# A change to a kernel

A Trainium2 kernel in raw Bass. Each change is traced through the code before it is run; then its result is given, and at the end why.

## The inputs

From the reference program:

~~~python
D_MODEL = 1024
BATCH = 1
SEQ = 256
DEPTH = 1
RET_HEADS = 4
RET_QK_DIM = 128
RET_V_DIM = 256
RET_CHUNK = 128
RET_QK_W = RET_HEADS * RET_QK_DIM
RET_V_W = RET_HEADS * RET_V_DIM
NA_HEADS = 8
NA_HEAD_DIM = 64
NA_W = NA_HEADS * NA_HEAD_DIM
GRID_W = 64
NA_WIN_ROWS = 8
NA_WIN_COLS = 16
NA_Q_BLOCK_COLS = 16
NA_K_BLOCK_COLS = 32
NA_REL_ROWS = 2 * NA_WIN_ROWS - 1
NA_REL_COLS = 2 * NA_WIN_COLS - 1
D_FF = 2816
RMS_EPS = 1e-6
ROPE_BASE = 10000.0
NEG_INF = -1e30
MIX_SPLITS = (RET_QK_W, RET_QK_W, RET_V_W, RET_V_W, NA_W, NA_W, NA_W, D_MODEL, D_MODEL)
MIX_IN_W = sum(MIX_SPLITS)
DEPTH_2 = 2
N_MIXERS = 2
N_MOBA_LAYERS = (DEPTH_2 + 1) // 2
N_DIFF_LAYERS = DEPTH_2 // 2
MOBA_HEAD_DIM = 64
MOBA_HEADS = D_MODEL // MOBA_HEAD_DIM
MOBA_BLOCK = 256
MOBA_TOPK = 3
MOBA_Q_CHUNK = 16
DIFF_HEAD_DIM = 64
DIFF_HEADS = D_MODEL // (2 * DIFF_HEAD_DIM)
DIFF_Q_BLOCK = 128
D_FF_2 = 4 * D_MODEL
ROPE_THETA = 500000.0
MOBA_ROT = MOBA_HEAD_DIM // 4
LN_EPS = 1e-5
def setup_inputs(seed=0):
    out = dict(first_inputs(seed))
    for name, value in second_inputs(seed + 1).items():
        if name != "x":
            out[name + "_2"] = value
    return out
def setup_inputs(seed=0):
    import zlib
    import numpy as np
    out = dict(_drawn_inputs(seed))
    spreads = {}
    factors = {'na_rel_bias': 8.0,
     'ffn2_post_norm': 3.357,
     'diff_lam_q1_2': 5.783,
     'diff_lam_k1_2': 4.168,
     'diff_lam_k2_2': 3.695,
     'diff_subln_g_2': 8.0}
    for name, (base, spread) in spreads.items():
        noise = np.random.default_rng([zlib.crc32(name.encode()), seed]).standard_normal(out[name].shape)
        drawn = base * np.exp(spread * noise) if base else spread * noise
        out[name] = __import__('jax').numpy.asarray(drawn.astype(out[name].dtype))
    for name, factor in factors.items():
        out[name] = (out[name] * factor).astype(out[name].dtype)
    return out
~~~

## The kernel

This version passes the check below. Parts that the changes do not touch are left out, as marked.

~~~python
from contextlib import ExitStack
import math
import numpy as np
import concourse.bass as bass
from concourse import mybir
ALU = mybir.AluOpType
ACT = mybir.ActivationFunctionType
AX = mybir.AxisListType
F32 = mybir.dt.float32
F32R = mybir.dt.float32r
U32 = mybir.dt.uint32
I32 = mybir.dt.int32
P = 128
SEQ = 256
NT = SEQ // P
D = 1024
KD = D // P
BANK = 512
# ... lines 19 to 128 left out
def two_blocks_kernel(nc, d, out):
    with ExitStack() as ctx:
# ... lines 131 to 133 left out
            return ctx.enter_context(nc.semaphore(name))
        def at(name, shape, offset):
            return nc.alloc_sbuf_tensor_at(name, shape, F32R, offset=offset)
        w_base = (nc.sbuf_base + 31) // 32 * 32
        w_raw = sb("w_raw", [P, RING, UNIT])
        lo_w = at("lo_w", [P, RING, UNIT], w_base)
        hi_w = sb("hi_w", [P, RING, UNIT], F32R)
        x = sb("x", [P, NT, D])
        xT_both = sb("xT", [P, KD, 2, SEQ], F32R)
        xT_hi, xT_lo = xT_both[:, :, 0, :], xT_both[:, :, 1, :]
        hT_hi = sb("hT_hi", [P, 4, SEQ], F32R)
        hT_lo = sb("hT_lo", [P, 4, SEQ], F32R)
        aux = sb("aux", [P, 4096])
        piece_acc = sb("piece_acc", [P, 2, BANK])
        piece_sums = sb("piece_sums", [P, 16 * N_PIECE])
        area_base = (nc.sbuf_base + 31) // 32 * 32
        area = sb("area", [P, 13824])
        hT2_hi = at("hT2_hi", [P, 4, SEQ], area_base + 4 * 8192)
        hT2_lo = at("hT2_lo", [P, 4, SEQ], area_base + 4 * 9216)
        ident = sb("ident", [P, P])
        quad = sb("quad", [P, P])
        table_in = sb("table_in", [P, 8])
        ln_eps = sb("ln_eps", [P, 1])
        root = sb("root", [P, NT])
        half_var = sb("half_var", [P, NT])
        vec_cols = sb("vec_cols", [P, 96])
        adab_cols = sb("adab_cols", [P, 96])
        mod_cols = sb("mod_cols", [P, 96])
        c_act = sb("c_act", [P, KD])
        aff_a = sb("aff_a", [P, 4, KD])
        aff_b = sb("aff_b", [P, 4, KD])
        decay = sb("decay", [P, 2 * RET_H])
        dk = sb("dk", [P, 6, 2 * RET_H])
        lam = sb("lam", [P, 4])
        subln = sb("subln", [P, P])
        na_mask = sb("na_mask", [P, GRID])
        sq = sb("sq", [P, NT, 2])
        rstd = sb("rstd", [P, NT])
        sq_x = sb("sq_x", [P, NT])
        rstd_x = sb("rstd_x", [P, NT])
        newton = sb("newton", [P, 4, 4 * NT])
        moments = sb("moments", [P, NT, 2])
        head_sq = sb("head_sq", [P, 4, NT])
        head_rstd = sb("head_rstd", [P, 4 * NT])
        head_eps = sb("head_eps", [P, 4, NT])
        head_root = sb("head_root", [P, 2, 2 * NT])
        shift = sb("shift", [P, NT])
        top = sb("top", [P, 2, 2, NT])
        total = sb("total", [P, 4, 4])
        inv = sb("inv", [P, 4])
        bst = sb("bst", [P, NT, 2, 6])
        last = sb("last", [P, 8])
        rel_dram = nc.dram_tensor("rel_scratch", (REL_USED * NA_H, GRID * P), F32, kind="Internal").ap()
        head_dram = nc.dram_tensor("head_scratch", (10, 32, 32, P), F32, kind="Internal").ap()
        na_dram = nc.dram_tensor("na_scratch", (NA_SENT, 16, 32, P), F32, kind="Internal").ap()
        p_dram = nc.dram_tensor("weights_scratch", (P_SENT, 24, 32, P), F32, kind="Internal").ap()
        mod_dram = nc.dram_tensor("mod_scratch", (96, P), F32, kind="Internal").ap()
        ps = ctx.enter_context(nc.psum_tensor("ps", [P, 8 * BANK], F32))
        def bank(b, n=1):
            return ps[:, b * BANK:(b + n) * BANK]
        def part(off, n, t=None):
            v = area[:, off:off + n]
            return v if t is None else v.rearrange("p (t n) -> p t n", t=t)
        act_s = part(0, NT * MLP_B, NT)
        hid = part(1024, NT * MLP_B, NT)
        zt = part(2048, NT * D, NT)
# ... lines 200 to 206 stand in the diff
        nv = part(6144, 1024, NT)
        y_nat = part(7168, 2048, NT)
        silu_rg = [part(0, 1024, NT), part(1024, 1024, NT)]
        stage = [part(7168, 1024, NT), part(8192, 1024, NT)]
        bias = [part(10240, 512, NT), part(10752, 512, NT)]
        scr = [part(11264 + 512 * i, 512) for i in range(5)]
        ret_probs, decays = scr[0:2], scr[2:4]
        decay_tmp = scr[4]
        na_scores, na_probs = scr[0], scr[1:3]
        na_probsT = [part(2048 + 512 * h, 512) for h in range(4)] + scr[3:5] + [part(9216 + 512 * h, 512) for h in range(2)]
        na_turned_P = [aux[:, 3072 + 512 * i:3584 + 512 * i] for i in range(2)]
        late_queries, late_turned = [part(0, 1024), part(1024, 1024)], [part(8192, 1024), part(3072, 1024)]
        q2T = [v.rearrange("p (t c n) -> p c t n", c=4, t=NT) for v in late_queries]
        moba_k2T = [part(2048, 1024, 4), part(3072, 1024, 4)]
        diff_k2T = [aux[:, 3072:4096].rearrange("p (c n) -> p c n", c=4), moba_k2T[1]]
        v2 = part(4096, 2048, NT)
        stage2 = [part(6144, 1024, NT), part(7168, 1024, NT)]
        o2 = part(8192, 2048, NT)
        probs = [part(10240, 768), part(11008, 768)]
        moba_probsT = part(11776, 768)
        moba_sent = [part(9216, 768), aux[:, 3072:3840], part(8192, 768), part(9216, 768)]
        probs_w, diff_probsT = part(11776, 384), part(12160, 384)
        rope2_t = [part(12544 + 128 * i, 128, NT) for i in range(4)]
        causal = part(13056, 3 * P)
        rot2 = part(13440, 4 * 8 * ROT).rearrange("p (c t n) -> p c t n", c=2, t=NT)
        vec_rows, later_rows, adab_rows = area[0:32, 0:P], area[0:64, 4608:4608 + P], area[0:96, 4608 + P:4608 + 2 * P]
        rel = area[0:REL_USED * NA_H, 11264 - P:11264]
        mod_rows = piece_acc[0:96, 0, 0:P]
        row_a, row_g, row_b = (aux[:, i * D:(i + 1) * D] for i in range(3))
        ffn_hT = [(hT_hi, hT_lo, 0), (hT_hi, hT_lo, 2), (hT2_hi, hT2_lo, 0)]
        mlp_hT = [(hT_hi, hT_lo, 0), (hT2_hi, hT2_lo, 0)]
        turned_hT = [(hT_hi, hT_lo, 0), (hT_hi, hT_lo, 2), (hT2_hi, hT2_lo, 0), (hT2_hi, hT2_lo, 2)]
        turned_lo, turned_sum, turned_sq = part(0, 512, 2), part(512, 512, 2), part(1024, 512, 2)
        relu_t = [aux[:, 1024 + 512 * i:1536 + 512 * i] for i in range(2)]
        rot1 = aux[:, 2048:2304].rearrange("p (c t n) -> p c t n", c=2, t=NT)
        rope1_t = [aux[:, 2304 + 256 * i:2560 + 256 * i] for i in range(4)]
        row_ffn = part(12288, D)
        lam_in, lam_prod = part(4096, 4 * HD, 4), part(4096 + 4 * HD, HD)
        ada_mlp = part(4096, 2 * UNIT)
        squares_of = aux[:, 3584:4096].rearrange("p (t n) -> p t n", t=NT)
        quarter_f32 = [aux[:, 3072:3584], aux[:, 3584:4096]]
        sq_dump = part(0, 4 * BANK, 4)
        head_squares = piece_acc[:, 1, :].rearrange("p (t n) -> p t n", t=NT)
        w_landed = [sem(f"w_landed{i}") for i in range(RING)]
        w_hi, w_lo, w_used = sem("w_hi"), sem("w_lo"), sem("w_used")
        act_done, hid_done = sem("act_done"), sem("hid_done")
        hidT, hidT_hi, hidT_lo = sem("hidT"), sem("hidT_hi"), sem("hidT_lo")
        up_low, up_sum, up_sq = sem("up_low"), sem("up_sum"), sem("up_squared")
        turned_hi_done, turned_lo_done = sem("turned_hi"), sem("turned_lo")
        part_done = sem("part_done")
        sq_done = sem("sq_done")
        shift_done = sem("shift_done")
        x_quarter, z_quarter = sem("x_quarter"), sem("z_quarter")
        xT_done, xT_out, xT_lo_done = sem("xT_done"), sem("xT_out"), sem("xT_lo_done")
        var_done, root_done = sem("var_done"), sem("root_done")
        xT_pair, xT_lo_pair = sem("xT_pair"), sem("xT_lo_pair")
        z_half, xT_half = sem("z_half"), sem("xT_half")
        third_part_taken = sem("third_part_taken")
        xT_hi_pair, xT_hi_done = sem("xT_hi_pair"), sem("xT_hi_done")
        norm_in, norm_root = sem("norm_in"), sem("norm_root")
        chunksT = sem("chunksT")
        ch_act, ch_lo = sem("ch_act"), sem("ch_lo")
        x_new = sem("x_new")
        xsq_done, rstd_x_done = sem("xsq_done"), sem("rstd_x_done")
        proj_out = sem("proj_out")
        rot_done, headT, headT_out = sem("rot_done"), sem("headT"), sem("headT_out")
        head_turned, head_saved, head_landed = sem("head_turned"), sem("head_saved"), sem("head_landed")
# ... lines 274 to 499 left out
        def _(pe):
# ... lines 501 to 835 left out
            def ret_scores(h):
                pe.wait_ge(head_landed, 2 * 16)
# ... lines 838 to 856 left out
            def na_scores_of(pair):
                pe.wait_ge(head_landed, 4 * 16)
# ... lines 859 to 1080 left out
        def _(act):
# ... lines 1082 to 1272 left out
                split_hi(u0 + 31)
                turned_hi(N_TURN - 1)
                split_hi(u0 + 32)
                if u0 == U_MLP1:
                    split_hi(u0 + 33)
                    split_hi(u0 + 34)
            act.dma_start(ident[:, :], d["ident"]).then_inc(ld_ident, 16)
            act.dma_start(vec_rows[0:KD, :], d["ffn1_pre_norm"].rearrange("o (k p) -> (o k) p", p=P)).then_inc(ld_gain, 16)
            act.wait_ge(table_zero, 2)
            act.activation(table_in[:, 1:2], table_in[:, 0:1], ACT.Copy)
            f1 = vec_cols[:, C_F1:C_F1 + KD]
            act.wait_ge(vec_out, 1)
            act.wait_ge(xT_done, 1)
            for c in (2, 3):
                src = ps[:, first_chunk(c):first_chunk(c) + P]
                act.activation(xT_hi[:, c, tile(0)], src, ACT.Copy, scale=f1[:, c:c + 1]).then_inc(first_x_hi, 1)
            act.wait_ge(first_landed, 32)
            for k in range(2):
                cols = slice(k * BANK, (k + 1) * BANK)
                act.activation(hi_w[:, 0, cols], w_raw[:, 0, cols], ACT.Copy).then_inc(first_hi, 1)
            act.wait_ge(w_landed[0], 32)
            for k, done in ((2, first_hi), (3, w_hi)):
                cols = slice(k * BANK, (k + 1) * BANK)
                act.activation(hi_w[:, 0, cols], w_raw[:, 0, cols], ACT.Copy).then_inc(done, 1)
            quarter_out(0, 0, 1, f1)
            quarter_out(0, 1, 1, f1)
            act.wait_ge(w_landed[ring_slot(1)], landed(1))
            for k in range(2):
                cols = slice(k * BANK, (k + 1) * BANK)
                act.activation(hi_w[:, 1, cols], w_raw[:, 1, cols], ACT.Copy).then_inc(first_hi, 1)
            act.activation(hi_w[:, 1, UNIT // 2:UNIT], w_raw[:, 1, UNIT // 2:UNIT], ACT.Copy).then_inc(w_hi, 1)
            split_hi(2)
            for t in range(NT):
                x_squares(-1, t)
            for u in range(3, AHEAD):
                split_hi(u)
            act.wait_ge(vec_out, 2)
            act.activation(c_act[:, :], vec_cols[:, C_C:C_C + KD], ACT.Silu).then_inc(c_done, 1)
            swiglu(U_FFN1, B_FFN1, 1, small_vectors)
            after_rms(S_FFN1, U_MIX, vec_cols[:, C_MIX:C_MIX + KD])
            def mix_out(b):
                name, j = MIX_BLOCKS[b]
                act.wait_ge(w_used, U_MIX + 2 * b + 2)
                if b == 0:
                    act.wait_ge(rstd_x_done, 2)
                if b in (2, 3):
                    act.wait_ge(head_turned, b - 1)
                if name == "rg" and j == 0:
                    act.wait_ge(ret_s, RET_H)
                if name == "gr":
                    act.wait_ge(gated, 2)
                if name == "gn":
                    act.wait_ge(ret_y, RET_H)
                    act.wait_ge(at_o, 4)
                func = {"rg": ACT.Silu, "gr": ACT.Sigmoid, "gn": ACT.Sigmoid}.get(name, ACT.Copy)
                col = slice(j * BANK, (j + 1) * BANK)
                for t in range(NT):
                    dst = {"rq": stage[0][:, t, :], "rk": stage[1][:, t, :], "nq": stage[0][:, t, :],
                           "nk": stage[1][:, t, :], "rv": v_nat[:, t, col], "nv": nv[:, t, :],
                           "rg": silu_rg[j][:, t, :], "gr": g_ret[:, t, col], "gn": g_na[:, t, col]}[name]
                    ins = act.activation(dst, bank(4 + 2 * (b % 2) + t), func, scale=rstd_x[:, t:t + 1])
                ins.then_inc(proj_out, 1)
            u = U_MIX
            for slot in range(2 * N_MIX):
                if slot % 2 == 0 and slot >= 2:
                    mix_out(slot // 2 - 1)
# ... lines 1339 to 1345 stand in the diff
                    act.wait_ge(ret_y, h + 1)
                    act.wait_ge(ret_sq, h)
                    if h >= 2:
                        act.wait_ge(ret_out, h - 1)
                    for t in range(NT):
                        off = (2 + h % 2) * BANK + t * RET_DV
                        ins = act.activation(squares_of[:, t, :], ps[:, off:off + RET_DV], ACT.Square,
                                             accum_out=head_sq[:, h % 2, t:t + 1])
                    ins.then_inc(ret_sq, 1)
                if slot in (5, 6, 10, 11):
                    h = (5, 6, 10, 11).index(slot)
                    act.wait_ge(exponent_done, h + 1)
                    act.activation(decays[h % 2], decays[h % 2], ACT.Exp).then_inc(decay_done, 1)
                if 0 <= slot - 15 < NA_H:
                    h = slot - 15
                    act.wait_ge(at_m, h + 1)
                    if h >= 2:
                        act.wait_ge(na_turned, h - 1)
                    for t in range(NT):
                        ins = act.activation(na_probs[h % 2][:, t * SEQ:(t + 1) * SEQ], na_scores[:, t * SEQ:(t + 1) * SEQ],
                                             ACT.Exp, scale=-1.0, bias=top[:, 0, 0, t:t + 1],
                                             accum_out=total[:, h % 2, t:t + 1])
                    ins.then_inc(at_e, 1)
                for pair in {21: (0,), 23: (1,), 25: (2, 3)}.get(slot, ()):
                    off = NA_BANK[pair] * BANK
                    act.wait_ge(at_o, 2 * pair + 2)
                    act.activation(hT_hi[:, pair, :], ps[:, off:off + SEQ], ACT.Copy).then_inc(ch_act, 1)
                split_hi(u + slot + AHEAD)
            mix_out(N_MIX - 1)
            for j in range(2):
# ... lines 1376 to 1382 stand in the diff
                split_hi(u + slot + AHEAD)
            chunk_his(CH_MERGED, 4, lambda k: 6 * BANK + k * SEQ, hT_hi, 0)
            for slot in range(2 * N_MIX + 5, 2 * N_MIX + 7):
                split_hi(u + slot + AHEAD)
            chunk_his(CH_MERGED + 4, 4, lambda k: k * SEQ, xT_hi, 4)
            split_hi(U_FFN2 + 1)
            after_rms(S_MIX, U_FFN2, vec_cols[:, C_F2:C_F2 + KD])
            swiglu(U_FFN2, B_FFN2, 3)
            after_rms(S_FFN2, U_MOBA, aff_a[:, 0, :], aff_b[:, 0, :])
            def attention(u0, pb, hb, ab, ch_o, diff):
                tb = ab - P_SENT - NA_SENT
                k2T = diff_k2T if diff else moba_k2T
                def project_out(b):
                    name, j = QKV_BLOCKS[b]
                    n = 2 * j + (name == "k")
                    act.wait_ge(w_used, u0 + 2 * b + 2)
                    if n == 2 and name == "q":
                        act.wait_ge(head_turned, 6 + hb // 2 + 1)
                    if n == 3 and name == "k":
                        act.wait_ge(headT, hb // 2 + 1)
                    for t in range(NT):
                        dst = v2[:, t, j * BANK:(j + 1) * BANK] if name == "v" else stage2[n % 2][:, t, :]
                        ins = act.activation(dst, bank(4 + 2 * (b % 2) + t), ACT.Copy)
                    ins.then_inc(proj_out, 1)
                def weights_out(c):
                    act.wait_ge(at_t, tb + c + 1)
                    if not diff and c == P_SENT:
                        act.wait_ge(p_saved, 64 * P_SENT)
                    act.wait_ge(at_o, ab + c)
                    n = 3 * P if diff else 6 * P
                    dst = diff_probsT if diff else moba_probsT
                    act.activation(dst[:, 0:n], ps[:, 2 * BANK:2 * BANK + n], ACT.Copy).then_inc(at_p, 1)
                def exps(c):
                    act.wait_ge(at_m, ab + c + 1)
                    if diff and c >= 4:
                        act.wait_ge(at_w, c - 3)
                    elif not diff and c >= 4:
                        act.wait_ge(at_shares, c - 3)
                    for e in range(2):
                        for t, cols in enumerate([slice(0, P), slice(P, 3 * P)]):
                            pr = probs[c % 2][:, e * 3 * P:(e + 1) * 3 * P][:, cols]
                            ins = act.activation(pr, pr, ACT.Exp, scale=-1.0, bias=top[:, c % 2, e, t:t + 1],
                                                 accum_out=total[:, c % 4, 2 * e + t:2 * e + t + 1])
                    ins.then_inc(at_e, 1)
                def squares(c):
                    act.wait_ge(at_o, ab + c + 1)
                    act.wait_ge(at_sq, c)
                    act.wait_ge(at_out, c)
                    for t in range(NT):
                        off = 3 * BANK + SEQ + t * P
                        ins = act.activation(head_squares[:, t, 0:P], ps[:, off:off + P], ACT.Square,
                                             accum_out=head_sq[:, c % 4, t:t + 1])
                    ins.then_inc(at_sq, 1)
                def modulation_rows(n):
                    act.wait_ge(mod_T, n + 1)
                    rows, off = (32, 3 * BANK + SEQ) if n else (64, 3 * BANK)
                    act.activation(mod_rows[0:rows, :], ps[0:rows, off:off + P], ACT.Copy).then_inc(mod_row, 1)
                def norm_root_of(n):
                    act.wait_ge(norm_in, n + 1)
                    act.activation(head_root[:, n, :], head_sq[:, 2 * n:2 * n + 2, :].rearrange("p c t -> p (c t)"),
                                   ACT.Sqrt, scale=1.0 / P).then_inc(norm_root, 1)
                def pair_his(n):
                    base = PAIR_BANK[n] * BANK
                    chunk_his(ch_o + 2 * n, 2, lambda k: base + k * SEQ, xT_hi, 2 * n)
                def output_hi(c):
                    act.wait_ge(at_o, ab + c + 1)
# ... lines 1449 to 1545 left out
        def _(vec):
# ... lines 1547 to 1830 left out
            def swiglu(u0, b0, first, p0, n_pieces, between=None, sums=None):
# ... lines 1832 to 1847 left out
                for i in range(N_FF - 2):
# ... lines 1849 to 1851 left out
                    if piece is not None and i > 0:
                        piece_half(piece, 0, aux)
                    hidden_lo(b, i, 2, ffn_hT[i % 3])
                    if piece is not None and i == 0:
                        piece_half(piece, 0, aux)
                    if piece is not None:
                        piece_half(piece, 1, aux)
# ... lines 1859 to 2040 left out
            for slot in range(2 * N_MIX):
# ... lines 2042 to 2065 left out
                    if h < NA_SENT:
                        vec.wait_ge(na_shares, h + 1)
                        if h >= 2:
                            vec.wait_ge(na_saved, 64 * (h - 1))
                        vec.transpose(na_turned_P[h % 2].rearrange("p (m t k) -> p m t k", m=NT, t=NT),
                                      na_probs[h % 2].rearrange("p (t m k) -> p m t k", m=NT, t=NT))\
                           .then_inc(na_turned, 1)
                if slot == 4:
                    later_vectors()
                if slot in (2, 4):
                    n = slot // 2 - 1
                    vec.wait_ge(proj_out, PB_MIX + n + 1)
                    if n == 1:
                        vec.wait_ge(rot_done, 1)
                    for t in range(NT):
                        rows = stage[n][:, t, :].rearrange("p (h c n) -> p h c n", h=RET_H, c=2)
                        a, b = rows[:, :, 0, :], rows[:, :, 1, :]
                        cos, sin = (rot1[:, i, t, :].unsqueeze(1).broadcast_to([P, RET_H, 64]) for i in range(2))
                        tm = [rope1_t[i].rearrange("p (h n) -> p h n", h=RET_H) for i in range(4)]
                        vec.tensor_tensor(tm[0], a, cos, ALU.mult)
                        vec.tensor_tensor(tm[1], b, sin, ALU.mult)
                        vec.tensor_tensor(tm[2], a, sin, ALU.mult)
                        then(vec.tensor_tensor(tm[3], b, cos, ALU.mult))
                        vec.tensor_tensor(a, tm[0], tm[1], ALU.subtract)
                        ins = vec.tensor_tensor(b, tm[2], tm[3], ALU.add)
                        if t == 0:
                            then(ins)
                    ins.then_inc(rot_done, 1)
                if slot in (2, 4, 6, 8):
                    n = slot // 2 - 1
                    vec.wait_ge(proj_out, PB_MIX + n + 1)
                    if n < 2:
                        vec.wait_ge(rot_done, n + 1)
                    if n >= 1:
                        vec.wait_ge(head_saved, 64 * n)
                    vec.transpose(turned, stage[n % 2].rearrange("p t n -> p (t n)")).then_inc(head_turned, 1)
                if 0 <= slot - 9 < RET_H:
                    h = slot - 9
                    vec.wait_ge(ret_s, h + 1)
                    vec.wait_ge(decay_done, h + 1)
                    if h >= 2:
                        vec.wait_ge(ret_y, h - 1)
                    vec.scalar_tensor_tensor(out=ret_probs[h % 2], in0=bank(h % 2), scalar=RET_DK ** -0.5,
                                             in1=decays[h % 2], op0=ALU.mult, op1=ALU.mult).then_inc(ret_p, 1)
                if slot in (5, 6, 10, 11):
                    h = (5, 6, 10, 11).index(slot)
                    if h >= 2:
                        vec.wait_ge(ret_p, h - 1)
                    then(vec.tensor_scalar(decay_tmp, relu_t[0], decay[:, h:h + 1], None, ALU.mult))
                    vec.scalar_tensor_tensor(out=decays[h % 2], in0=relu_t[1], scalar=decay[:, RET_H + h:RET_H + h + 1],
                                             in1=decay_tmp, op0=ALU.mult, op1=ALU.add).then_inc(exponent_done, 1)
                if 0 <= slot - 11 < RET_H:
                    h = slot - 11
                    vec.wait_ge(ret_sq, h + 1)
                    rsqrt(head_rstd[:, 0:NT], head_sq[:, h % 2, :], NT, 1.0 / RET_DV, RMS_EPS)
                    for t in range(NT):
                        off = (2 + h % 2) * BANK + t * RET_DV
                        ins = vec.tensor_scalar(y_nat[:, t, h * RET_DV:(h + 1) * RET_DV], ps[:, off:off + RET_DV],
                                                head_rstd[:, t:t + 1], None, ALU.mult)
                    ins.then_inc(ret_out, 1)
                if slot in (16, 18):
                    j = slot // 2 - 8
                    vec.wait_ge(proj_out, PB_MIX + 8 + j)
                    vec.wait_ge(ret_out, RET_H)
                    col = slice(j * BANK, (j + 1) * BANK)
                    vec.tensor_tensor(y_nat[:, :, col], y_nat[:, :, col], silu_rg[j], ALU.mult).then_inc(gated, 1)
# ... lines 2132 to 2139 stand in the diff
                    vec.wait_ge(ch_act, CH_NA + pair + 1)
                    vec.tensor_tensor(hT_lo[:, pair, :], ps[:, off:off + SEQ], hT_hi[:, pair, :].bitcast(F32),
                                      ALU.subtract).then_inc(ch_lo, 1)
                split_lo(U_MIX + slot + AHEAD)
            def both(first):
                return bank(first, 2).rearrange("p (t n) -> p t n", t=NT)
            u = U_MIX + 2 * N_MIX
            cols = [slice(0, BANK), slice(BANK, 2 * BANK)]
# ... lines 2148 to 2154 stand in the diff
            split_lo(u + AHEAD)
            for n in range(2):
                vec.wait_ge(w_used, u + n + 1)
                vec.wait_ge(proj_out, PB_MIX + N_MIX)
                vec.tensor_tensor(g_na[:, :, cols[n]], g_na[:, :, cols[n]], both(6 - 2 * n), ALU.mult)\
                   .then_inc(half_merged, 1)
                split_lo(u + n + 1 + AHEAD)
            split_lo(u + 3 + AHEAD)
            def merge(n):
                vec.wait_ge(w_used, u + 4 + 2 * n)
                vec.wait_ge(half_merged, n + 1)
                then(vec.tensor_tensor(g_ret[:, :, cols[n]], g_ret[:, :, cols[n]], both(2 * n), ALU.mult))
                vec.tensor_tensor(g_ret[:, :, cols[n]], g_ret[:, :, cols[n]], g_na[:, :, cols[n]], ALU.add)\
                   .then_inc(merged, 1)
            merge(0)
            split_lo(u + 4 + AHEAD)
            chunk_los(CH_MERGED, 4, lambda k: 6 * BANK + k * SEQ, hT_hi, hT_lo, 0)
            split_lo(u + 5 + AHEAD)
            merge(1)
            split_lo(u + 6 + AHEAD)
            chunk_los(CH_MERGED + 4, 4, lambda k: k * SEQ, xT_hi, xT_lo, 4)
            split_lo(u + 7 + AHEAD)
            after_rms(S_MIX, U_FFN2, row_a, 1.0)
            swiglu(U_FFN2, B_FFN2, 0, PIECES[0], PIECES[1], sums=first_modulation)
            after_rms(S_FFN2, U_MOBA, row_ffn, 0.5)
            def attention(u0, pb, hb, ab, ch_o, diff):
                tb = ab - P_SENT - NA_SENT
                k2T = diff_k2T if diff else moba_k2T
                def rotate(n):
                    buf = stage2[n % 2]
                    vec.wait_ge(proj_out, pb + 3 * (n // 2) + n % 2 + 1)
                    if n == 0:
                        vec.wait_ge(ld_tab, 16 * 5)
                    vec.wait_ge(rot_done, hb + 2 + n)
                    rows = buf.rearrange("p t (h n) -> p t h n", n=HD)
                    a, b = rows[:, :, :, 0:ROT], rows[:, :, :, ROT:2 * ROT]
                    cos, sin = (rot2[:, i, :, :].rearrange("p t (h n) -> p t h n", n=ROT) for i in range(2))
                    tm = [r.rearrange("p t (h n) -> p t h n", n=ROT) for r in rope2_t]
                    vec.tensor_tensor(tm[0], a, cos, ALU.mult)
                    vec.tensor_tensor(tm[1], b, sin, ALU.mult)
                    vec.tensor_tensor(tm[2], a, sin, ALU.mult)
                    then(vec.tensor_tensor(tm[3], b, cos, ALU.mult))
                    vec.tensor_tensor(a, tm[0], tm[1], ALU.subtract)
                    vec.tensor_tensor(b, tm[2], tm[3], ALU.add).then_inc(rot_done, 1)
                    if n in (0, 2):
                        vec.wait_ge(rot_done, hb + 2 + n + 1)
                        vec.transpose(late_turned[n // 2], buf.rearrange("p t n -> p (t n)")).then_inc(head_turned, 1)
                def heads_out(n):
                    if n in (0, 2):
                        return
                    vec.wait_ge(headT, hb // 2 + n // 2 + 1)
                    vec.tensor_copy(k2T[n // 2], bank(0, 2).rearrange("p (c n) -> p c n", c=4)).then_inc(headT_out, 1)
                def scores(c):
                    vec.wait_ge(at_s, ab + c + 1)
                    if c >= 1:
                        vec.wait_ge(at_e, ab + c - 1)
                    if diff and c >= 2:
                        vec.wait_ge(at_w, c - 1)
                    elif not diff and 2 <= c < P_SENT + 2:
                        vec.wait_ge(p_turned, c - 1)
                    elif not diff and c >= 2:
                        vec.wait_ge(at_t, tb + c - 1)
                    for e in range(2):
                        for t, cols in enumerate([slice(0, P), slice(P, 3 * P)]):
                            ins = vec.tensor_tensor_reduce(
                                out=probs[c % 2][:, e * 3 * P:(e + 1) * 3 * P][:, cols], in0=bank(e)[:, cols],
# ... lines 2221 to 2383 left out
            after_ln(S_MLP1, U_DIFF)
            attention(U_DIFF, PB_DIFF, 4, NA_H + 8, CH_DIFF_O, True)
            after_ln(S_DIFF, U_MLP2)
            mlp(U_MLP2, B_MLP2, T_MLP2, S_DIFF)
            finish()
        @block.gpsimd
        def _(pool):
            def vector(dst, src):
                pool.dma_start(dst, src).then_inc(ld_vec2, 16)
            pool.memset(rel[:, :], 0.0).then_inc(rel_zero, 1)
            pool.wait_ge(first_landed, 32)
            for col, name in ((C_MIX, "mix_pre_norm"), (C_F2, "ffn2_pre_norm"), (C_C, "c_2")):
                pool.dma_start(vec_rows[col:col + KD, :], d[name].rearrange("o (k p) -> (o k) p", p=P)).then_inc(ld_vec, 16)
            def const(dst, src):
                pool.dma_start(dst, src).then_inc(ld_const, 16)
            def row(dst, src):
                pool.dma_start(dst, src.to_broadcast([P, D])).then_inc(ld_row, 16)
            ada = [d["ada_w_2"][layer].rearrange("(k p) n -> p k n", p=P) for layer in range(2)]
            def modulation(p0, n, buf):
                for p in range(p0, p0 + n):
                    layer, i = p // (N_PIECE // 2), p % (N_PIECE // 2)
                    for half in range(2):
                        if p >= 1:
                            pool.wait_ge(mod_step, KD * (p - 1) + 4 * half + 4)
                        dst = buf[:, half * UNIT:(half + 1) * UNIT].rearrange("p (k n) -> p k n", k=4)
                        pool.dma_start(dst, ada[layer][:, 4 * half:4 * half + 4, i * BANK:(i + 1) * BANK])\
                            .then_inc(mod_landed[half], 16)
            pool.wait_ge(w_lo, AHEAD)
            const(decay[:, 0:RET_H], d["ret_decay_fwd"].to_broadcast([P, RET_H]))
            const(decay[:, RET_H:2 * RET_H], d["ret_decay_bwd"].to_broadcast([P, RET_H]))
            for i, name in enumerate(("diff_lam_q1_2", "diff_lam_k1_2", "diff_lam_q2_2", "diff_lam_k2_2")):
                const(lam_in[:, i, :], d[name].to_broadcast([P, HD]))
            const(subln[:, :], d["diff_subln_g_2"].to_broadcast([P, P]))
            const(na_mask[:, :], d["na_mask"])
            const(quad[:, :], d["quad"])
            vector(later_rows[0:32, :], d["ln_g_2"].rearrange("l j (k p) -> (l j k) p", p=P))
            vector(later_rows[32:64, :], d["ln_b_2"].rearrange("l j (k p) -> (l j k) p", p=P))
            vector(adab_rows[:, :], d["ada_b_2"].rearrange("l (k p) -> (l k) p", p=P))
            pool.wait_ge(w_lo, RING + 1)
            modulation(0, 4, aux)
            row(row_ffn, d["ffn1_post_norm"])
            modulation(4, PIECES[0] - 4, aux)
            pool.wait_ge(rel_zero, 1)
            pad = GRID - 1 - REL_C // 2
            for h in range(NA_H):
                pool.dma_start(rel[h * REL_USED:(h + 1) * REL_USED, pad:pad + REL_C],
                               d["na_rel_bias"][0, h, 8 - GRID_R:7 + GRID_R, :]).then_inc(rel_in, 16)
            pool.wait_ge(rel_in, 16 * NA_H)
            pool.dma_start(rel_dram.rearrange("r (q c) -> r q c", c=P),
                           rel.unsqueeze(1).broadcast_to([REL_USED * NA_H, GRID, P])).then_inc(rel_out, 16)
            pool.wait_ge(rel_out, 16)
            def bias_of(h):
                if h >= 2:
                    pool.wait_ge(at_m, h - 1)
                if h >= 1:
                    pool.wait_ge(bias_in, 64 * h)
                for r in range(GRID_R):
                    src = bass.AP(tensor=rel_dram.tensor, offset=(h * REL_USED + GRID_R - 1 - r) * GRID * P + GRID - 1,
                                  ap=[[P - 1, GRID], [GRID * P, GRID_R], [1, GRID]])
                    rows = slice((r % 2) * GRID, (r % 2 + 1) * GRID)
                    dst = bias[h % 2][rows, r // 2, :].rearrange("p (k c) -> p k c", c=GRID)
                    pool.dma_start(dst, src).then_inc(bias_in, 16)
            def heads_saved(n, src):
                pool.wait_ge(head_turned, n + 1)
                for a in range(4):
                    rows = slice(32 * a, 32 * a + 32)
                    pool.dma_start(head_dram[n].rearrange("y i k -> i y k")[:, :, rows],
                                   src[rows, :].rearrange("p (y j) -> p y j", j=32)).then_inc(head_saved, 16)
            def heads_loaded(n, dst):
                pool.wait_ge(head_saved, 64 * (n + 1))
                pool.dma_start(dst.rearrange("p (x n) -> p x n", n=P),
                               head_dram[n].rearrange("(x b) i n -> (b i) x n", b=4)).then_inc(head_landed, 16)
            def heads_exchanged(n, src, dst):
                heads_saved(n, src)
                heads_loaded(n, dst)
            pool.wait_ge(mod_step, KD * PIECES[0])
            row(row_a, d["mix_post_norm"])
            for i in range(2):
                pool.dma_start(relu_t[i], d["relu_t"][i]).then_inc(ld_tab, 16)
            pool.dma_start(rot1.rearrange("p c t n -> p (c t n)"), d["rot1"]).then_inc(ld_tab, 16)
            for h in range(2):
                bias_of(h)
            for n in range(4):
# ... lines 2467 to 2476 stand in the diff
            modulation(PIECES[0], PIECES[1], aux)
            pool.wait_ge(x_quarter, quarter(S_FFN2, 1, 1))
            pool.dma_start(causal, d["causal"]).then_inc(ld_tab, 16)
            pool.dma_start(rot2.rearrange("p c t n -> p (c t n)"), d["rot2"]).then_inc(ld_tab, 16)
            pool.wait_ge(mod_row, 1)
            pool.dma_start(mod_dram[0:64, :], mod_rows[0:64, :]).then_inc(mod_st, 16)
            pool.wait_ge(mod_st, 16)
            for n, s in enumerate((S_MOBA, S_MLP1, S_DIFF, S_MLP2)):
                layer, j = n // 2, n % 2
                r0 = 48 * layer + 24 * j + 16
                row(row_a, mod_dram[r0:r0 + KD, :].rearrange("k p -> (k p)").unsqueeze(0))
                row(row_g, d["ln_g_2"][layer, j:j + 1, :])
                row(row_b, d["ln_b_2"][layer, j:j + 1, :])
                if s == S_MLP2:
                    continue
                if s == S_MOBA:
                    pool.wait_ge(z_quarter, 1)
                    modulation(PIECES[0] + PIECES[1], PIECES[2], ada_mlp)
                pool.wait_ge(x_new, NT * (n + 1))
                if s == S_MLP1:
                    pool.wait_ge(mod_row, 2)
                    pool.dma_start(mod_dram[64:96, :], mod_rows[0:32, :]).then_inc(mod_st, 16)
                    pool.wait_ge(mod_st, 32)
            z = zt[:, 0, half_cols(1)]
            pool.wait_ge(ld_row, 16 * 3 * (S_MLP2 - S_MOBA + 2))
            pool.wait_ge(side_normed, 1)
            pool.tensor_tensor(z, z, row_g[:, half_cols(1)], ALU.mult).then_inc(side_gated, 1)
            pool.wait_ge(side_gated, 1)
            pool.tensor_tensor(x[:, 0, half_cols(1)], z, row_b[:, half_cols(1)], ALU.add).then_inc(side_fin, 1)
def _tables():
    tok = np.arange(SEQ)
    tables = {"ident": np.eye(P, dtype=np.float32), "quad": np.tile(np.eye(32, dtype=np.float32), (4, 4))}
    qc = np.arange(P) % GRID
    start = np.clip(qc - 8, 0, GRID - 16)
    kc = np.arange(GRID)
    inside = (kc[None, :] >= start[:, None]) & (kc[None, :] < start[:, None] + 16)
    tables["na_mask"] = np.where(inside, 0.0, NEG).astype(np.float32)
    tri = np.where(np.arange(P)[None, :] <= np.arange(P)[:, None], 0.0, NEG).astype(np.float32)
    tables["causal"] = np.concatenate([tri, np.zeros_like(tri), tri], axis=1)
    dist = np.stack([tok[None, :] - (np.arange(P)[:, None] + P * m) for m in range(NT)], axis=1).reshape(P, NT * SEQ)
    tables["relu_t"] = np.stack([np.maximum(dist, 0), np.maximum(-dist, 0)]).astype(np.float32)
    def rotary(inv):
        ang = tok.astype(np.float32)[:, None] * inv[None, :]
        cs = np.stack([np.cos(ang), np.sin(ang)]).astype(np.float32)
        return cs.reshape(2, NT, P, -1).transpose(2, 0, 1, 3)
    lin = np.linspace(0.0, 1.0, RET_DK // 2, dtype=np.float32)
    tables["rot1"] = rotary((1.0 / (np.float32(10000.0) ** lin)).astype(np.float32)).reshape(P, -1)
    inv2 = np.float32(500000.0) ** (-np.arange(0, 2 * ROT, 2, dtype=np.float32) / np.float32(2 * ROT))
    r2 = rotary(inv2.astype(np.float32))
    tables["rot2"] = np.tile(r2[:, :, :, None, :], (1, 1, 1, 8, 1)).reshape(P, -1)
    return {k: np.ascontiguousarray(v) for k, v in tables.items()}
def kernel(**inputs):
    import concourse.bacc as bacc
    from concourse.bass_utils import run_bass_kernel_spmd as run
    nc = bacc.Bacc("TRN2", target_bir_lowering=False, num_devices=1)
    arrays, aps = {}, {}
    for name, value in {**inputs, **_tables()}.items():
        a = np.ascontiguousarray(value)
        arrays[f"in_{name}"] = a
        aps[name] = nc.dram_tensor(f"in_{name}", a.shape, mybir.dt.from_np(a.dtype), kind="ExternalInput").ap()
    out = nc.dram_tensor("out_0", (1, SEQ, D), F32, kind="ExternalOutput").ap()
    two_blocks_kernel(nc, aps, out)
    return run(nc, [arrays], core_ids=[0]).results[0]["out_0"]
~~~

## The check

Each version is built for the chip and then run in the instruction-level simulator with its race detector on. The run must end, and the outputs must be finite and agree with the reference within bounds. A version can fail by a data race, a semaphore race, a deadlock, NaN or inf, wrong values, a read of memory that it has not written, or a refusal by the build. The simulator fills memory that was never written with NaN and refuses most reads of bytes that still belong to an earlier tile. The race detector takes semaphore waits and drains, with what follows from them, as order. Queue order serves between TensorE's matmuls and transposes, except in the row-tile case below; on another engine it does not order a compute instruction's write after an earlier compute instruction's read, whatever the distance. It also counts as data races, when nothing orders them, two engines on one PSUM bank and 32-partition quadrant, reads included; two matmuls from different row tiles of one tiling mode into one bank and quadrant; and two Pool instructions in which different Q7 cores both read or both write the same 16 partitions, the cores being counted from each operand's start partition. A wait on an engine's compute instruction covers its earlier compute instructions. Most reads of SBUF or PSUM bytes last written under another tensor's name are refused, padding included.

## Change 1, to the kernel above

~~~diff
--- before.py
+++ after.py
@@ -200,7 +200,7 @@
         mix_heads = [part(off, 1024) for off in (0, 1024, 4096, 5120)]
         qT, kT, nqT, nkT = [v.rearrange("p (t c n) -> p c t n", c=4, t=NT) for v in mix_heads]
         turned = part(9216, 1024)
-        y_landed = [aux[:, 1024 + 1024 * j:2048 + 1024 * j] for j in range(2)]
+        y_rows = [aux[:, 1024 + 1024 * j:2048 + 1024 * j] for j in range(2)]
         g_ret = part(0, 2048, NT)
         v_nat = part(2048, 2048, NT)
         g_na = v_nat
@@ -1339,7 +1339,6 @@
                 if NA_SENT <= slot - 17 < NA_H:
                     h = slot - 17
                     act.wait_ge(at_t, h - NA_SENT + 1)
-                    act.wait_ge(head_saved, 64 * 6)
                     act.activation(na_probsT[h], bank(2), ACT.Copy).then_inc(at_p, 1)
                 if 0 <= slot - 11 < RET_H:
                     h = slot - 11
@@ -1376,7 +1375,7 @@
                 act.wait_ge(head_landed, 16 * (4 + j + 1))
                 for t in range(NT):
                     dst = xT_hi[:, 4 * j:4 * j + 4, tile(t)]
-                    src = y_landed[j].rearrange("p (t c n) -> p t c n", c=4, t=NT)[:, t]
+                    src = y_rows[j].rearrange("p (t c n) -> p t c n", c=4, t=NT)[:, t]
                     ins = act.activation(dst, src, ACT.Copy)
                 ins.then_inc(ch_act, 4)
             for slot in range(2 * N_MIX, 2 * N_MIX + 5):
@@ -2132,8 +2131,7 @@
                 if slot in (17, 19):
                     j = slot // 2 - 8
                     vec.wait_ge(gated, j + 1)
-                    vec.wait_ge(head_saved, 64 * (4 + j))
-                    vec.transpose(turned.rearrange("p (t n) -> p t n", t=NT), y_nat[:, :, j * BANK:(j + 1) * BANK])\
+                    vec.transpose(y_rows[j].rearrange("p (t n) -> p t n", t=NT), y_nat[:, :, j * BANK:(j + 1) * BANK])\
                        .then_inc(head_turned, 1)
                 for pair in {21: (0,), 23: (1,), 25: (2, 3)}.get(slot, ()):
                     off = NA_BANK[pair] * BANK
@@ -2148,7 +2146,7 @@
             for j in range(2):
                 vec.wait_ge(ch_act, CH_RET + 4 * j + 4)
                 for t in range(NT):
-                    src = y_landed[j].rearrange("p (t c n) -> p t c n", c=4, t=NT)[:, t]
+                    src = y_rows[j].rearrange("p (t c n) -> p t c n", c=4, t=NT)[:, t]
                     hi, lo = (x_part[:, 4 * j:4 * j + 4, tile(t)] for x_part in (xT_hi, xT_lo))
                     ins = vec.tensor_tensor(lo, src, hi.bitcast(F32), ALU.subtract)
                 ins.then_inc(ch_lo, 4)
@@ -2467,10 +2465,11 @@
                 heads_exchanged(n, turned, mix_heads[n])
             for h in range(2, NA_H):
                 bias_of(h)
-                if h in (4, 6):
-                    heads_saved(2 + h // 2, turned)
-                if h in (5, 7):
-                    heads_loaded(1 + (h + 1) // 2, y_landed[(h - 5) // 2])
+            for j in range(2):
+                heads_saved(4 + j, y_rows[j])
+            pool.wait_ge(head_saved, 64 * 6)
+            for j in range(2):
+                heads_loaded(4 + j, y_rows[j])
             pool.wait_ge(x_quarter, quarter(S_MIX, 1, 1))
             row(row_ffn, d["ffn2_post_norm"])
             pool.wait_ge(xT_lo_done, quarter(S_FFN2, 1, 1))
~~~

### Trace

1. The hunks in order.
   - `y_landed` becomes `y_rows`, the same two views: `aux` columns 1024..2047 and 2048..3071.
   - ACT, slot loop: `act.wait_ge(head_saved, 64 * 6)` goes from before the `na_probsT[h]` copy out of `bank(2)`.
   - ACT, chunk loop: the source is renamed.
   - VectorE, slots 17 and 19: `vec.wait_ge(head_saved, 64 * (4 + j))` goes, and the transpose writes `y_rows[j]` instead of `turned` (area 9216..10239).
   - VectorE, low-part loop: the source is renamed.
   - Pool: the saves and loads of n = 4, 5 leave the bias loop. Both saves follow it, then a wait for `head_saved` 384, then both loads into the same `y_rows[j]`.

2. New write at slot 17: `y_rows[0]` covers `relu_t[0]` (1024..1535) and `relu_t[1]` (1536..2047). Is it ordered after their last reads? VectorE reads both at slots 5, 6, 10 and 11. VectorE queue order does not order a later write after a read. The slot-11 instruction increments `exponent_done` to 4. ACT waits for that, runs Exp and raises `decay_done` to 4. VectorE waits for `decay_done` 4 at slot 12 (h = 3). The preceding `tensor_scalar` read of `relu_t[0]` is earlier on the same engine and is covered. Slot 17 therefore follows the reads by semaphore.

3. New write at slot 19: `y_rows[1]` covers `rot1` (2048..2303), `rope1_t[0]` and `[1]` (2304..2815) and half of `rope1_t[2]` (2816..3071). Their printed use is the rotation at slots 2 and 4. The last one increments `rot_done`, and slot 4 then runs `vec.wait_ge(rot_done, n + 1)` with n = 1, so value 2. That covers the reads. `na_turned_P` starts at 3072 and `squares_of` at 3584, both outside. The earlier DMA fills of the tables precede the rotation and decay work that reads them; the printed lines do not show every `ld_tab` wait, but it is untouched.

4. Transpose legality: the input `y_nat[:, :, j*512:(j+1)*512]` is [128, 2, 512]; the output is 1024 columns viewed as [128, 2, 512], fp32 in SBUF, as `turned` was. Both start at partition 0. The `gated` wait before it still orders the read of `y_nat` after its product.

5. The removed VectorE wait protected `turned` from being overwritten while save 3 or save 4 read it. No such overwrite remains at slots 17 and 19. The two transposes have separate destinations, so the second need not await the first save.

6. The removed ACT wait: `na_probsT[6]` and `[7]` are area 9216..10239, exactly `turned`. Can ACT overwrite it while save 3 still reads? `heads_loaded(3)` waits for `head_saved` 256, so load 3 is issued after save 3 ends. `na_scores_of` waits for `head_landed` 4 * 16. Scores feed VectorE, which signals `at_m`, and ACT waits for `at_m` before its exponentials. The copy at slot 23 (h = 6) comes well after that. The chain closes the overlap, and the write of `turned` by the n = 3 transpose lies before it too.

7. Did that wait also protect other `na_probsT` views? Views 0..3 share area 2048..4095 with `v_nat`; ACT has waited for `ret_y` 4 at slot 14. Views 4 and 5 are `decays[1]` and `decay_tmp`; `ret_y` 4 lies behind the last `ret_probs`, which read `decays[1]`, and `decay_tmp` was read before that. The value of `NA_SENT` is left out, but no choice opens a printed gap.

8. Pool, counts. After n = 0..3 `head_saved` is 256. The bias loop ends with h = 7, which waits for `at_m` 6 and `bias_in` 448. Save 4 waits for `head_turned` 5 (slot 17) and save 5 for 6 (slot 19). Eight DMAs of 16 bring 256 to 384. The explicit wait for 384 is the full total, so mixed increments of the two saves cannot satisfy it early. The inner waits for 320 and 384 then pass at once.

9. In-place reload: load j overwrites `y_rows[j]`, the source of save j. The wait for 384 means both saves have finished reading and `head_dram[4]` and `[5]` are written. The VectorE transposes lie behind `head_turned`. Data order holds.

10. The loads share `head_landed`, which goes 64, 80, 96. ACT waits for 80 before reading `y_rows[0]` and for 96 before `y_rows[1]`. Both loads are now issued back to back, so can load 5 supply increments towards 80? On the chip, the Trainium skill's DMA page warns that two DMAs in flight on one semaphore can fill a count with mixed engine completions, so the wait for 80 is weaker than it looks.

11. Comparison with loads 1 and 2: PE waits for 32 in `ret_scores`, while load 2 follows save 2, which waits only on `head_turned`. No printed line awaits `head_landed` 32 before load 2. That sharing already exists on the same Pool queue in the version stated to pass, though there a `head_saved` wait on a later DMA of that queue stands between loads. In the new code none stands between loads 4 and 5. If the check counts increments of one queue as ordered, 80 is load 4; if only the intervening wait orders them, 80 is a semaphore race. This stays the open risk.

12. Deadlock: VectorE no longer waits on saves 4 and 5, and ACT waits for `head_landed` 80 only after the slot loop. Pool reaches the saves after `at_m` 6, which needs only bias 0..5, already issued; bias 7 then serves the last head. No cycle forms.

13. Later overwrites: Pool waits for `x_quarter` of S_MIX and `xT_lo_done` of S_FFN2 before `modulation(..., aux)`, after the chunk readers. Nothing printed writes `aux` 1024..3071 between slot 17 and the `ch_lo` readers except the slot-19 transpose and the two loads.

14. Weighing: the data hazards close by `decay_done`, `rot_done`, the `head_landed` 64 chain and the 384 wait. The riskiest new access is the in-place reload, closed by `pool.wait_ge(head_saved, 64 * 6)`. The residual doubt is step 10, a semaphore race on `head_landed` 80. Since the same queue already feeds that semaphore with several loads, a pass is the likelier forecast.

Verdict before the run: it passes the check (chance of passing: 66 in 100).

### Result

The version failed with a semaphore race.

~~~text
SemaphoreRace: Activation (I-7266) waits for semaphore $150 head_landed >= 80, which can be met by Pool (I-11015) (incremented it to 80) and also by Pool (I-11017) (incremented it to 96): on hardware the wait may pass after either.
~~~

## Trying a fix

Steps 10 and 11 found this fault: Activation I-7266 is the `head_landed` wait for 80 with j = 0, Pool I-11015 is load 4 and I-11017 is load 5. Load 5 must be issued after load 4's increments, which a Pool wait for 80 between them supplies.

~~~diff
--- before.py
+++ after.py
@@ -2470,4 +2470,5 @@
             pool.wait_ge(head_saved, 64 * 6)
             for j in range(2):
+                pool.wait_ge(head_landed, 16 * (4 + j))
                 heads_loaded(4 + j, y_rows[j])
             pool.wait_ge(x_quarter, quarter(S_MIX, 1, 1))
~~~

With j = 0 the new wait is for 64, which loads 0 to 3 supply; with j = 1 it is for 80, so load 5 comes after every increment that ACT's wait counts. Neither wait needs later work, so no cycle forms. The remaining risk is a fault hidden by the first, such as one opened by the removed `head_saved` waits; the traced chains make that unlikely. Chance of passing: 88 in 100.

The patched version passed the check.

The run confirms that the patched version passes the check; it was not run on a chip. The patch cures the fault and gives up the overlap of loads 4 and 5. No run tested the two waits apart. The one for 64 should already be met when Pool passes its wait for `at_m` 6, by the chain of step 6, part of which lies in left-out lines. "Load 5 must be issued after load 4's increments" is too strong: a wait that counts both loads' increments would also be safe.

## Why change 1 failed

Among DMAs that share one semaphore, an increment that a wait did not count is safe only when it is ordered after the wait or after the increments that the wait counted. In the passing kernel save 5 stood between the two loads, and load 5 waited for it, so load 4 was likely counted as complete there.

A chip is exposed too (not run). ACT could copy parts of `y_rows[0]` that load 4 has not replaced.

The trace in hindsight. Step 14 went wrong: "Since the same queue already feeds that semaphore with several loads, a pass is the likelier forecast." Steps 10 and 11 had the fault in hand, and step 8 had even noted that "The inner waits for 320 and 384 then pass at once". The weighing nevertheless leaned on increments from one queue counting as ordered, though step 10 had just cited the skill's warning against that for DMAs. Its claim that the data hazards close is also too broad: ACT's read of `y_rows[0]` after load 4 rests on the very wait for 80 that was in doubt.

The printed code decided it. The old order was save 4, load 4, save 5, load 5, and the wait before load 5 needed save 5. The new order leaves nothing waited for that was issued after load 4. The earlier loads were thus no precedent: each `heads_exchanged` puts a waited save between one load and the next.

The patched version passed, so the check found no second fault behind the first. Step 3 has a slip: columns 2816..3071 are all of `rope1_t[2]`, not half of it; the `rot_done` wait covers the whole view all the same. Step 12 has another: the removed VectorE waits were for 256 and 320, which are the saves up to 3 and up to 4, as step 5 has it, and never for save 5. Its finding of no cycle stands.

To carry over. When a change groups DMAs that share one semaphore, check for each wait on an intermediate value that the later DMA's increments are ordered after that wait, or after the increments that it counts; otherwise wait for the total of all the DMAs that may be in flight.
